# A change to a kernel

A Trainium2 kernel in raw Bass. Each change is traced through the code before it is run; then its result is given, and at the end why.

## The inputs

From the reference program:

~~~python
D_MODEL = 1024
BATCH = 1
SEQ = 256
DEPTH = 1
DEC_BATCH = 8
DEC_SEQ = 1
PAST_LEN = 2048
PAGE_SIZE = 128
N_META = 16
RET_HEADS = 4
RET_DK = 128
RET_DV = 256
RET_QK = RET_HEADS * RET_DK
RET_V = RET_HEADS * RET_DV
CHUNK = 128
LEAD_PAD = (-N_META) % CHUNK
ROPE_BASE = 10000.0
POOL_WINDOWS = (2, 4, 8, 16)
POOL_GROUPS = 4
POOL_GROUP_DIM = D_MODEL // 8
POOL_WIDTH = POOL_GROUPS * POOL_GROUP_DIM
POOL_BUF = max(POOL_WINDOWS) - 1
N_EXPERTS = 32
TOP_K = 4
D_FF = D_MODEL
SWIGLU_LIMIT = 7.0
SWIGLU_ALPHA = 1.702
MOE_BLOCK = 128
EPS = 1e-6
IN_WIDTHS = (RET_QK, RET_QK, RET_V, RET_V, POOL_WIDTH, D_MODEL, D_MODEL)
IN_TOTAL = sum(IN_WIDTHS)
IN_SPLITS = tuple(int(s) for s in np.cumsum(IN_WIDTHS)[:-1])
kernel_name = "gated_retention_pool_moe_step"
_drawn_inputs = setup_inputs
def setup_inputs(seed: int = 0) -> dict:
    key = jax.random.key(seed)
    ks = jax.random.split(key, 24)
    f32 = jnp.float32
    nrm = lambda k, shape, s: jax.random.normal(k, shape, f32) * s
    return {
        "x_prompt": nrm(ks[0], (BATCH, SEQ, D_MODEL), 1.0),
        "x_sample": nrm(ks[1], (DEC_BATCH, DEC_SEQ, D_MODEL), 1.0),
        "state_ret": nrm(ks[2], (DEPTH, DEC_BATCH, RET_HEADS, RET_DK, RET_DV), 0.5),
        "state_pool": nrm(ks[3], (DEPTH, DEC_BATCH, POOL_BUF, POOL_WIDTH), 1.0),
        "meta_tokens": nrm(ks[4], (N_META, D_MODEL), 1.0),
        "norm_mix": 1.0 + nrm(ks[5], (DEPTH, D_MODEL), 0.05),
        "w_in": nrm(ks[6], (DEPTH, D_MODEL, IN_TOTAL), D_MODEL ** -0.5),
        "ret_gn": 1.0 + nrm(ks[7], (DEPTH, RET_V), 0.05),
        "pool_w": nrm(ks[8], (DEPTH, POOL_GROUPS, POOL_GROUP_DIM, POOL_GROUP_DIM), POOL_GROUP_DIM ** -0.5),
        "pool_scale": 1.0 + nrm(ks[9], (DEPTH, POOL_WIDTH), 0.05),
        "w_ret_branch": nrm(ks[10], (DEPTH, RET_V, D_MODEL), RET_V ** -0.5),
        "w_pool_branch": nrm(ks[11], (DEPTH, POOL_WIDTH, D_MODEL), POOL_WIDTH ** -0.5),
        "w_out": nrm(ks[12], (DEPTH, D_MODEL, D_MODEL), D_MODEL ** -0.5),
        "norm_ffn": 1.0 + nrm(ks[13], (DEPTH, D_MODEL), 0.05),
        "w_router": nrm(ks[14], (DEPTH, D_MODEL, N_EXPERTS), D_MODEL ** -0.5),
        "b_router": nrm(ks[15], (DEPTH, N_EXPERTS), 0.01),
        "w_gate_up": nrm(ks[16], (DEPTH, N_EXPERTS, D_MODEL, 2 * D_FF), D_MODEL ** -0.5),
        "b_gate_up": nrm(ks[17], (DEPTH, N_EXPERTS, 2 * D_FF), 0.02),
        "w_down": nrm(ks[18], (DEPTH, N_EXPERTS, D_FF, D_MODEL), D_FF ** -0.5),
        "b_down": nrm(ks[19], (DEPTH, N_EXPERTS, D_MODEL), 0.02),
        "norm_final": 1.0 + nrm(ks[20], (D_MODEL,), 0.05),
    }
def setup_inputs(seed=0):
    import zlib
    import numpy as np
    out = dict(_drawn_inputs(seed))
    spreads = {}
    factors = {'b_gate_up': 5.648, 'b_down': 6.54}
    for name, (base, spread) in spreads.items():
        noise = np.random.default_rng([zlib.crc32(name.encode()), seed]).standard_normal(out[name].shape)
        drawn = base * np.exp(spread * noise) if base else spread * noise
        out[name] = __import__('jax').numpy.asarray(drawn.astype(out[name].dtype))
    for name, factor in factors.items():
        out[name] = (out[name] * factor).astype(out[name].dtype)
    return out
~~~

## The kernel

This version passes the check below. Parts that the changes do not touch are left out, as marked.

~~~python
from contextlib import ExitStack
import numpy as np
import concourse.bass as bass
from concourse import mybir
F32 = mybir.dt.float32
F32R = mybir.dt.float32r
I32 = mybir.dt.int32
U32 = mybir.dt.uint32
ALU = mybir.AluOpType
ACT = mybir.ActivationFunctionType
AX = mybir.AxisListType
P = 128
D = 1024
KD = D // P
WARM = 6
NPR, NS, NM = 256, 8, 16
NT = NPR + NS
NA = NT + NM
H, DK, DV = 4, 128, 256
PG = 4
WINDOWS = (2, 4, 8, 16)
PBUF = 15
NE = 32
# ... lines 24 to 31 left out
UNIT = 2048
SLOT = 2 * UNIT
RING = 8
RING_EARLY = 6
# ... lines 36 to 45 left out
V0, K0, Q0, P0, G0, GA0, GB0 = 0, 8, 12, 16, 20, 28, 36
# ... lines 47 to 76 left out
    last = 0
# ... lines 78 to 83 left out
MIX_SLOTS = 4
C_PB = N_IN // 2
# ... lines 86 to 136 left out
def build(nc, ins, outs):
    x_prompt, x_sample, state_ret, state_pool, meta = (
        ins[n] for n in ("x_prompt", "x_sample", "state_ret", "state_pool", "meta_tokens"))
    y_prompt, y_sample, ret_prompt, pool_prompt, ret_sample, pool_sample = outs
    with ExitStack() as ctx:
        def sem(name):
            return ctx.enter_context(nc.semaphore(name))
# ... lines 144 to 146 left out
        def msb(name, n):
            return sb(name, n, F32, mixer_only)
        ring = sb("ring", RING_EARLY * SLOT)
        def slot(s):
            if s < RING_EARLY:
                return ring[:, s * SLOT:(s + 1) * SLOT]
# ... lines 153 to 158 stand in the diff
            early[0] += n
            assert early[0] <= 8 * UNIT
            return ring[:, o:o + n]
        state_s = in_ring(4 * H * DV).rearrange("p (s h v) -> p s h v", s=4, h=H)
        k_only = in_ring(2 * DK).rearrange("p (s d) -> p s d", s=2)
        rope_x = in_ring(2 * NA).rearrange("p (s t) -> p s t", s=2)
        rope_y = in_ring(2 * NA).rearrange("p (s t) -> p s t", s=2)
        v_T = in_ring(2 * NA).rearrange("p (s t) -> p s t", s=2)
        hist = in_ring(PG * P)
        p_rows = in_ring(PG * P)
        q_only = in_ring(H * NS * 32).rearrange("p (h b c) -> p h b c", h=H, b=NS)
# ... lines 170 to 172 left out
        def const(name):
            o, w = CONST[name]
            return consts[:, o:o + w] if o < N_KEPT else mix_consts[:, o - N_KEPT:o - N_KEPT + w]
        ident, ones = const("ident"), const("ones")
# ... lines 177 to 179 left out
        params = sb("params", 28 + 16 * NE)
        norm_mix, gn_w, pool_scale, norm_ffn = (params[:, a:b] for a, b in ((0, 8), (8, 16), (16, 20), (20, 28)))
        b_gu = params[:, 28:28 + 16 * NE].rearrange("p (e m) -> p e m", e=NE)
        small = sb("small", 136)
        stats = small[:, 0:24].rearrange("p (h s) -> p h s", h=H)
        moments = small[:, 24:32].rearrange("p (h s) -> p h s", h=H)
        spread = small[:, 32:36]
        sumsq, rms, rstd = small[:, 40:44], small[:, 44:47], small[:, 48:51]
# ... lines 188 to 201 left out
        u_T = msb("u_T", KD * NA).rearrange("p (k t) -> p k t", k=KD)
# ... lines 203 to 205 left out
        win_all = msb("win", 2 * (NM + NPR))
        assert KD * NA + vk.shape[1] + N_CONST - N_KEPT + PG * (NM + NPR) + 2 * (NM + NPR) >= (RING - RING_EARLY) * SLOT
        x_kept = msb("x_kept", KD * NA).rearrange("p (k t) -> p k t", k=KD)
        qk = msb("qk", H * NT + H * NA)
        q_T = qk[:, 0:H * NT].rearrange("p (h t) -> p h t", h=H)
        k_T = qk[:, H * NT:].rearrange("p (h t) -> p h t", h=H)
        gate_a = qk[:, 0:KD * NT].rearrange("p (k t) -> p k t", k=KD)
        tok = vk[:, 0:3 * D].rearrange("p (t d) -> p t d", t=3)
        v_tok = vk[:, 0:2 * D].rearrange("p (t v) -> p t v", t=2)
        k_tok = vk[:, 2 * D:2 * D + 2 * H * DK].rearrange("p (t d) -> p t d", t=2)
        small_rows = vk[:, 2 * D + 2 * H * DK:]
        v_few, k_few, k_meta = small_rows[:, 0:DV], small_rows[:, DV:DV + DK], small_rows[:, DV + DK:]
        o_s = normed[:, 2, 0:DV]
# ... lines 219 to 225 stand in the diff
        ret_s = rs.rearrange("p (s h v) -> p s h v", s=2, h=H)
        sc = msb("sc", 2 * H * P)
        scores = sc.rearrange("p (c h i) -> p c h i", c=2, h=H)
        qd_all = msb("qd", 2 * H * P)
        qd = qd_all.rearrange("p (c h i) -> p c h i", c=2, h=H)
        match = qd_all[:, 0:3 * TOPK * NE].rearrange("p (t j e) -> p t j e", t=3, j=TOPK)
        pool_w = msb("pool_w", PG * P).rearrange("p (g e) -> p g e", g=PG)
# ... lines 233 to 239 stand in the diff
        late_ring = sb("late_ring", (RING - RING_EARLY) * SLOT)
        x_T = sb("x_T", KD * P).rearrange("p (k j c) -> p k j c", k=KD, j=2)
        act_T = sb("act_T", 2 * KD * CAP).rearrange("p (j k c) -> p j k c", j=2, k=KD)
        h_raw = sb("h_raw", 2 * D).rearrange("p (j f) -> p j f", j=2)
        hg, hu, hs = (sb(n, KD * CAP).rearrange("p (m c) -> p m c", m=KD) for n in ("hg", "hu", "hs"))
        out_hi, out_lo = sb("out_hi", D, F32R), sb("out_lo", D, F32R)
        one_hot, pair_hot, gated = (sb(n, 3 * P).rearrange("p (t j c) -> p t j c", t=3, j=2)
                                    for n in ("one_hot", "pair_hot", "gated"))
        w_final = sb("w_final", D)
        b_dn = sb("b_dn", D)
# ... lines 250 to 258 left out
        psum = ctx.enter_context(nc.psum_tensor("psum", [P, 8, 512], F32))
# ... lines 260 to 264 left out
        x_in = [sem(f"x_in{t}") for t in range(3)]
        ident_in, consts_in, rows_in, hist_in, misc_in, final_in = (
            sem(n) for n in ("ident_in", "consts_in", "rows_in", "hist_in", "misc_in", "final_in"))
        wmix_in = [sem(f"wmix_in{s}") for s in range(MIX_SLOTS)]
        state_in = [sem(f"state_in{s}") for s in range(4)]
# ... lines 270 to 279 stand in the diff
            sem(n) for n in ("pooled_ready", "k_only_ready", "k_meta_ready", "few_cleared"))
        outer_read, o_s_ready, ret_out = sem("outer_read"), sem("o_s_ready"), sem("ret_out")
        spread_ready, spread_rooted = sem("spread_ready"), sem("spread_rooted")
# ... lines 283 to 289 stand in the diff
                             "place_ready"))
        dve_step, act_step, pool_step = sem("dve_step"), sem("act_step"), sem("pool_step")
        used, half_done = sem("used"), sem("half_done")
        one_hot_ready, pair_hot_ready, gated_ready, gathered, x_ready = (
            sem(n) for n in ("one_hot_ready", "pair_hot_ready", "gated_ready", "gathered", "x_ready"))
        raw_ready, hidden_turned, hidden_took, silu_ready, act_ready = (
            sem(n) for n in ("raw_ready", "hidden_turned", "hidden_took", "silu_ready", "act_ready"))
        gate_biased, gate_clipped, up_clipped = sem("gate_biased"), sem("gate_clipped"), sem("up_clipped")
        down_half, out_ready, out_split, hot_ready = (sem(n) for n in ("down_half", "out_ready", "out_split", "hot_ready"))
        gates_turned, g_T_ready, g_b_ready, scattered, y_added = (
            sem(n) for n in ("gates_turned", "g_T_ready", "g_b_ready", "scattered", "y_added"))
        gated_turned = sem("gated_turned")
        y_first_ready = sem("y_first_ready")
        bias_in, last_in = sem("bias_in"), [sem(f"last_in{i}") for i in range(3)]
        later_in = [sem(f"later_in{i}") for i in range(3)]
        x_second_ready, zeros_ready = sem("x_second_ready"), sem("zeros_ready")
        y_whole, y_kept, y_returned, y_restored = (sem(n) for n in ("y_whole", "y_kept", "y_returned", "y_restored"))
        ffn_in, b_gu_in, gates_ready = (sem(n) for n in ("ffn_in", "b_gu_in", "gates_ready"))
        y_full, y_sq, y_summed, y_weighted, y_rms, y_rstd, y_ready, y_s_ready = (
            sem(n) for n in ("y_full", "y_sq", "y_summed", "y_weighted", "y_rms", "y_rstd", "y_ready", "y_s_ready"))
        class Steps:
            def __init__(self, eng, s):
                self.eng, self.s, self.n, self.base = eng, s, 0, 0
            def __call__(self, ins):
                self.n += 1
                ins.then_inc(self.s, 1)
                return ins
            def wait(self):
                self.eng.wait_ge(self.s, self.n + self.base)
# ... lines 319 to 338 left out
        def load_chunk(sp, chunks, p, c, b=0):
            j, part, k = chunks[c]
            s = chunk_slot(chunks, c, b)
            if part == "gu":
                e = 2 * (0 if chunks is HEAD else p) + j
                src = gu_w[bass.ds(e, 1), :, k, :].rearrange("a p f -> p (a f)")
                sp.dma_start(slot(s), src).then_inc(expert_in[s], 16)
                return
            e, h = 2 * (p - 1 + j) + k % 2, k // 2
            if chunks is not LAST:
                src = dn_w[bass.ds(e, 1), :, h, :].rearrange("a p f -> p (a f)")
                sp.dma_start(slot(s), src).then_inc(expert_in[s], 16)
                return
            final = c == len(LAST) - 1
            for i, n in [(i, 1) for i in range(4)] if final else ((0, 2), (2, 2)):
                for x in range(2):
                    to = chunk_slot(chunks, c - 1 + x, b)
                    src = dn_w[bass.ds(e - 1 + x, 1), :, h, i * D:(i + n) * D].rearrange("a p f -> p (a f)")
                    sp.dma_start(slot(to)[:, i * D:(i + n) * D], src).then_inc(
# ... lines 358 to 360 left out
        def _(sp):
# ... lines 362 to 365 left out
            for t in range(2):
                sp.dma_start(tok[:, t, :], x_prompt[0, t * P:(t + 1) * P, :]).then_inc(x_in[t], 16)
            sp.wait_ge(cleared, 2)
            sp.dma_start(tok[0:NS, 2, :], x_sample.rearrange("b s d -> (b s) d")).then_inc(x_in[2], 16)
            sp.dma_start(tok[NS:NS + NM, 2, :], meta).then_inc(x_in[2], 16)
            def mix_chunk(i):
                kind, c = CHUNKS[i]
                s = i % MIX_SLOTS
                if i >= MIX_SLOTS:
                    sp.wait_ge(tile_done, last_tile(i - MIX_SLOTS) + 1)
                dst = unit(8 + s)
                if kind == "in":
# ... lines 378 to 383 stand in the diff
                else:
                    src = (w_ret if kind == "ret" else w_out)[:, :, c * 256:c * 256 + 256]
                    dst = dst.rearrange("p (k n) -> p k n", k=KD)
# ... lines 387 to 395 stand in the diff
            for s in range(4):
                sp.wait_ge(state_out[s], 32)
            sp.wait_ge(stored, 16 * 3)
            for s in range(2, 4):
                load_chunk(sp, HEAD, None, s)
            for i in range(C_PB, len(CHUNKS)):
                mix_chunk(i)
            sp.wait_ge(dve_took, T_OUT - T_YB)
            for s in range(RING_EARLY, RING):
                load_chunk(sp, HEAD, None, s)
            for s in range(2):
                sp.wait_ge(tile_done, last_tile(len(CHUNKS) - MIX_SLOTS + 2 * s + 1) + 1)
                load_chunk(sp, HEAD, None, 4 + s)
            def stream(r, chunks, p, b=0):
                for c in range(len(chunks)):
                    if chunks is LAST and chunks[c][1] == "dn" and chunks[c][2] % 2 == 0:
                        continue
                    sp.wait_ge(used, chunk_number(r, chunks, p, c) - RING + 1)
# ... lines 414 to 417 left out
            sp.wait_ge(passes_ready, 1)
# ... lines 419 to 428 left out
            sp.wait_ge(y_first_ready, 1)
            sp.dma_start(y_prompt[0, 0:P, :], normed[:, 0, :]).then_inc(y_out, 16)
            sp.wait_ge(y_s_ready, 1)
            sp.dma_start(y_sample.rearrange("b s d -> (b s) d"), normed[0:NS, 2, :]).then_inc(y_out, 16)
            sp.wait_ge(y_out, 16 * 3)
            sp.wait_ge(stored, 16 * 3)
            sp.wait_ge(ret_out, 16)
            for s in range(4):
                sp.wait_ge(state_out[s], 32)
        @block.gpsimd
        def _(pool):
            step = Steps(pool, pool_step)
            nc.gpsimd.memset(small[:, 0:4], 1.0).then_inc(cleared, 1)
            nc.gpsimd.memset(y_sums, 0.0).then_inc(zeroed, 1)
            nc.gpsimd.memset(tok[:, 2, :], 0.0).then_inc(cleared, 1)
            nc.gpsimd.memset(place[:, :, :], FAR).then_inc(zeroed, 1)
            nc.gpsimd.memset(k_few[:, :], 0.0).then_inc(few_cleared, 1)
            nc.gpsimd.memset(q_only[:, :, :, :], 0.0).then_inc(few_cleared, 1)
            pool.wait_ge(wmix_in[0], 16)
# ... lines 448 to 453 stand in the diff
            pool.dma_start(w_router, ins["w_router"].rearrange("l (k p) e -> p (l k) e", p=P)).then_inc(misc_in, 16)
            pool.dma_start(b_router[:, :], ins["b_router"].broadcast_to([P, NE])).then_inc(misc_in, 16)
            pool.dma_start(ffn_pairs.rearrange("p (k i) -> p k i", i=2),
                           ins["norm_ffn"].rearrange("l (k p i) -> p (l k) i", p=P, i=2)).then_inc(ffn_in, 16)
            pool.dma_start(pool_sample[0, :, 0:PBUF - 1, :], state_pool[0, :, 1:PBUF, :]).then_inc(stored, 16)
            def only_k(b):
                if b >= 2:
                    pool.wait_ge(aux_done, AUX_AT[("outer", b - 2)] + 1)
                nc.gpsimd.tensor_scalar(k_only[:, b % 2], k_few, const("of_row")[:, b:b + 1], None,
                                        ALU.mult).then_inc(k_only_ready, 1)
            pool.wait_ge(consts_in, 32)
            pool.wait_ge(aux_took, AUX_AT[("k", 3)] + 1)
            nc.gpsimd.tensor_scalar(k_meta, k_few, const("meta_dec"), None, ALU.mult).then_inc(k_meta_ready, 1)
# ... lines 467 to 469 left out
            for g, w in enumerate(WINDOWS):
                pool.wait_ge(act_took, P0 + g + 1)
                src, lag = p_ext[:, g], 1
                for i in range(g + 1):
                    dst = win[:, i % 2]
                    step(nc.gpsimd.tensor_tensor(dst[:, 2 * lag - 1:n], src[:, 2 * lag - 1:n],
                                                 src[:, lag - 1:n - lag], ALU.add))
                    step.wait()
                    src, lag = dst, 2 * lag
# ... lines 479 to 481 left out
                step.wait()
                step(nc.gpsimd.tensor_scalar(hist_sum[:, g], hist_sum[:, g], 1.0 / w, None, ALU.mult))
                step(nc.gpsimd.tensor_tensor(pooled[:, g, 0:NPR], src[:, NM:n], p_ext[:, g, NM:n], ALU.subtract))
                step.wait()
                nc.gpsimd.tensor_tensor(pooled[:, g, NPR:NT], hist_sum[:, g], p_s[:, g],
                                        ALU.subtract).then_inc(pooled_ready, 1)
            pool.wait_ge(params_ready, 1)
            pool.wait_ge(misc_in, 3 * 16)
            nc.gpsimd.tensor_tensor(w_router, w_router, norm_ffn.rearrange("p (k e) -> p k e", e=1).broadcast_to(
                [P, KD, NE]), ALU.mult).then_inc(router_ready, 1)
# ... lines 492 to 507 left out
            pool.dma_start(pool_sample[0, :, PBUF - 1, :], p_rows[32:32 + NS, :]).then_inc(stored, 16)
# ... lines 509 to 514 left out
            pool.dma_start(b_dn[0:NE, :], ins["b_down"].rearrange("l e d -> (l e) d")).then_inc(bias_in, 16)
            pool.dma_start(w_final[:, :], ins["norm_final"].rearrange("(a d) -> a d", a=1).broadcast_to([P, D])).then_inc(
                final_in, 16)
        @block.tensor
        def _(pe):
            mm = pe.matmul
            def aux(a):
# ... lines 522 to 525 left out
                if kind == "v":
                    j = a[1]
                    pe.wait_ge(act_took, V0 + j + 1)
                    src = v_T[:, j % 2]
# ... lines 530 to 532 left out
                elif kind == "k":
                    j = a[1]
                    pe.wait_ge(roped, j + 1)
                    src = k_T[:, j]
# ... lines 537 to 549 left out
                elif kind == "s_meta":
                    pe.wait_ge(k_meta_ready, 1)
                    for h in range(H):
                        few = slice(32 * h, 32 * h + NS + NM)
# ... lines 554 to 579 left out
                elif kind == "outer":
                    b = a[1]
                    pe.wait_ge(k_only_ready, b + 1)
                    for h in range(H):
                        few = slice(32 * h, 32 * h + NS + NM)
# ... lines 585 to 612 left out
            def add_last_logits():
                d = KD - 1
                pe.wait_ge(dve_took, T_OUT + d - T_YB + 1)
                for t in (0, 2, 1):
                    c0, n = TILES[t]
                    last = mm(psum[0:n, 3, t * NE:(t + 1) * NE], y_T[:, d, c0:c0 + n], w_router[:, d], start=False,
                              stop=False)
                last.then_inc(logits_done, 1)
            def add_squares(of, final):
                for t in range(3):
                    last = mm(psum[:, 3, 3 * NE + t:3 * NE + t + 1], of[:, t * P:(t + 1) * P], ones[:, 0:1], start=False,
                              stop=final and t == 2)
                return last
            pe.wait_ge(few_cleared, 1)
# ... lines 627 to 647 stand in the diff
                o = psum[:, n % 3]
                if n < N_IN:
# ... lines 650 to 656 stand in the diff
                        pe.wait_ge(misc_in, 3 * 16)
                    g = n - T_POOL
                    pe.wait_ge(pooled_ready, g + 1)
                    mm(o[:, 0:NT], pool_w[:, g], pooled[:, g], start=True, stop=True).then_inc(tile_done, 1)
                    continue
                elif n < T_YA:
                    d = n - T_YB
                    i, cols, x, width, nk = C_PB + d // 4, (d % 4) * P, pooled, NT, PG
                    w = unit(8 + i % MIX_SLOTS).rearrange("p (k n) -> p k n", k=PG)
                    if d == 0:
                        pe.wait_ge(act_took, T_YB)
                else:
                    d = n - (T_YA if n < T_OUT else T_OUT)
                    i = (C_RET if n < T_OUT else C_OUT) + d // 2
                    cols, width, nk = (d % 2) * P, NT, KD
                    x = z_T if n < T_OUT else gate_a
                    w = unit(8 + i % MIX_SLOTS).rearrange("p (k n) -> p k n", k=KD)
                    if n == T_YA:
# ... lines 675 to 689 stand in the diff
                        add_parts((0, 1, 2, 3))
# ... lines 691 to 696 stand in the diff
                    read_state(n - 25)
            fold_parts()
            pe.wait_ge(y_squared, KD - 1)
            add_squares(squares_sum, False)
            add_last_logits()
            pe.wait_ge(y_squared, KD)
            add_squares(squares_last, True).then_inc(squares_summed, 1)
            for t, (c0, n) in enumerate(TILES):
                for d in range(KD):
                    last = pe.transpose(banks((4, 6, 0)[t], 2)[0:n, d * P:(d + 1) * P], y_T[:, d, c0:c0 + n], ident)
# ... lines 707 to 716 left out
            mm(psum[:, 2, 2 * NE:3 * NE], ones, chosen[:, 1], start=False, stop=True).then_inc(placed, 1)
# ... lines 718 to 974 left out
                finish(passes)
        @block.scalar
        def _(act_e):
            step = Steps(act_e, act_step)
# ... lines 979 to 997 stand in the diff
                if n < K0:
                    if n >= 2:
                        act_e.wait_ge(aux_done, AUX_AT[("v", n - 2)] + 1)
                    last = nc.scalar.copy(v_T[:, n % 2], ps[:, 0:NA])
                elif n < P0:
                    j = n - K0
                    if j >= 2:
                        act_e.wait_ge(roped, j - 1)
                    w = NA if n < Q0 else NT
                    nc.scalar.copy(rope_y[0:64, j % 2, 0:w], ps[64:128, 0:w])
# ... lines 1008 to 1020 left out
                elif n < N_IN:
                    if n == GB0:
                        act_e.wait_ge(aux_done, AUX_AT[("outer", NS - 1)] + 1)
# ... lines 1024 to 1028 left out
                if n in ROOT_AFTER:
# ... lines 1030 to 1032 left out
                    A(spread[:, 0:heads], moments[:, 0:heads, 1], ACT.Sqrt, bias=const("eps")[:, 0:1]).then_inc(
# ... lines 1034 to 1036 left out
            nc.scalar.copy(logit_parts[:, :], psum[:, 7, 0:NT]).then_inc(parts_took, 1)
            act_e.wait_ge(squares_summed, 1)
            A(rms, psum[:, 3, 3 * NE:3 * NE + 3], ACT.Sqrt, bias=const("eps")[:, 0:1], scale=1.0 / D).then_inc(rms_done, 1)
            act_e.wait_ge(zeroed, 6)
            act_e.wait_ge(rstd_ready, 2)
            for t, (_, n) in enumerate(TILES):
                act_e.wait_ge(y_turned, t + 1)
                A(normed[0:n, t], banks((4, 6, 0)[t], 2)[0:n], ACT.Copy, scale=rstd[0:n, t:t + 1]).then_inc(xn_ready, 1)
            def exponents():
                act_e.wait_ge(neg_ready, 1)
                for t, (_, n) in enumerate(TILES):
                    A(expd[0:n, t], logits[0:n, t], ACT.Exp, bias=neg_top[0:n, t:t + 1]).then_inc(exp_ready, 1)
                A(sumsq[0:1, 0:1], sumsq[0:1, 0:1], ACT.Silu).then_inc(out_split, 1)
            def take_hidden(r, p, j, last):
                act_e.wait_ge(half_done, NE * r + 2 * p + j + 1)
                nc.scalar.copy(h_raw[:, j, 0:512], psum[:, 2 * j]).then_inc(raw_ready, 1)
                act_e.wait_ge(used, last + 1)
                nc.scalar.copy(h_raw[:, j, 512:D], psum[:, 2 * j + 1]).then_inc(raw_ready, 1)
            def silu(r, p, j):
                act_e.wait_ge(gate_clipped, NE * r + 2 * p + j + 1)
                A(hs[:, :, :], hg[:, :, :], ACT.Silu, scale=ALPHA).then_inc(silu_ready, 1)
            def take_gates(r, p, bank, gate):
                act_e.wait_ge(gated_turned, NPAIR * r + p + 1)
                A(g_T[:, :], psum[:, bank, 0:NT], ACT.Copy, accum_out=gate).then_inc(g_T_ready, 1)
            def take_down(r, p, last, gate):
                act_e.wait_ge(down_half, NPAIR * r + p + 1)
                act_e.wait_ge(g_T_ready, NPAIR * r + p + 1)
                A(out_hi[:, 0:512], psum[:, 4], ACT.Copy, scale=gate).then_inc(out_ready, 1)
                act_e.wait_ge(used, last + 1)
                A(out_hi[:, 512:D], psum[:, 5], ACT.Copy, scale=gate).then_inc(out_ready, 1)
# ... lines 1067 to 1069 left out
            def one_pass(r, known=None):
# ... lines 1071 to 1073 left out
                nc.scalar.copy(g_b[0:NE, :], psum[0:NE, 3, 0:NT]).then_inc(g_b_ready, 1)
# ... lines 1075 to 1098 left out
            def finish(passes):
                for i, (n, t) in enumerate(Y_HALVES):
# ... lines 1101 to 1103 left out
                    A(y_squares[t][0:rows_n, c], y_tok(t)[0:rows_n, c], ACT.Square,
                      accum_out=y_sums[0:rows_n, 3 * n + t:3 * n + t + 1]).then_inc(y_sq, 1)
                act_e.wait_ge(y_summed, 1)
                A(rms, y_sum, ACT.Sqrt, bias=const("eps")[:, 0:1], scale=1.0 / D).then_inc(y_rms, 1)
                act_e.wait_ge(y_weighted, 6)
                act_e.wait_ge(y_rstd, 1)
                A(normed[:, 1], normed[:, 1], ACT.Copy, scale=rstd[:, 1:2]).then_inc(y_ready, 1)
# ... lines 1111 to 1115 left out
            with act_e.Else():
                with act_e.Fori(0, NPASS - 1) as past:
                    r = past + 1
                    with act_e.If(passes > r):
                        act_e.wait_ge(y_whole, r)
                        for t, (_, n) in enumerate(TILES):
                            nc.scalar.copy(y_rows[t][0:n], y_tok(t)[0:n]).then_inc(y_kept, 1)
# ... lines 1123 to 1125 left out
        def _(dve):
            V = nc.vector
            step = Steps(dve, dve_step)
            def aux(a):
                i = AUX_AT[a]
                dve.wait_ge(aux_done, i + 1)
                kind, bank = a[0], AUX_BANKS[a][0]
# ... lines 1133 to 1142 stand in the diff
                    V.tensor_scalar(k_tok[:, :, c], ps[:, 0:2 * P].rearrange("p (t c) -> p t c", t=2),
                                    const("k_dec")[:, j:j + 1], None, ALU.mult)
                    if j == 0:
                        dve.wait_ge(few_cleared, 1)
                    last = V.tensor_copy(k_few[32 * j:32 * j + NS + NM], ps[0:NS + NM, 2 * P:3 * P])
                elif kind == "b_gu":
                    last = V.tensor_copy(params[:, 28:28 + 512].rearrange("p (r i) -> p i r", i=4),
                                         ps.rearrange("p (i r) -> p i r", i=4))
                elif kind == "hist":
                    for g, w in enumerate(WINDOWS):
# ... lines 1153 to 1177 left out
                elif kind == "z_s":
# ... lines 1179 to 1182 left out
                    step.wait()
# ... lines 1184 to 1190 left out
            def group_norm(i, ps, heads):
                for h in range(heads):
                    step(V.bn_stats(stats[:, h], ps[:, h * DV:(h + 1) * DV]))
                step.wait()
                for h in range(heads):
                    last = V.bn_aggr(moments[:, h], stats[:, h])
                last.then_inc(spread_ready, 1)
                dve.wait_ge(spread_rooted, i + 1)
                step(V.reciprocal(spread[:, 0:heads], spread[:, 0:heads]))
                step.wait()
                for h in range(heads):
# ... lines 1202 to 1230 stand in the diff
                    dve.wait_ge(act_took, n + 1)
                    if j == 0:
                        dve.wait_ge(consts_in, 32)
                    s = DK ** -0.5 if j < H else 1.0
                    w = NA if j < H else NT
                    x, y = rope_x[:, j % 2, 0:w], rope_y[:, j % 2, 0:w]
                    step(V.scalar_tensor_tensor(x, x, s, const("cos")[:, 0:w], ALU.mult, ALU.mult))
                    step(V.scalar_tensor_tensor(y, y, s, const("sin")[:, 0:w], ALU.mult, ALU.mult))
                    step.wait()
                    if j < H:
                        V.tensor_tensor(k_T[:, j], x, y, ALU.add).then_inc(roped, 1)
                    else:
# ... lines 1243 to 1247 left out
                        V.tensor_tensor(q_T[:, h], x[:, 0:NT], y[:, 0:NT], ALU.add).then_inc(roped, 1)
                        if h == H - 1:
                            dve.wait_ge(roped, 8)
                elif T_YB <= n < T_YA:
# ... lines 1252 to 1254 left out
                    V.tensor_tensor(gate_b[:, d], psum[:, n % 3, 0:NT], gate_b[:, d], ALU.mult).then_inc(dve_took, 1)
                elif T_YA <= n:
# ... lines 1257 to 1261 left out
                    step.wait()
                    V.tensor_tensor(gate_a[:, d], gate_a[:, d], gate_b[:, d], ALU.add).then_inc(dve_took, 1)
                for a in AUX_AFTER[n]:
                    aux(a)
                if n == 33:
                    dve.wait_ge(outer_read, NS)
                    group_norm(2, psum[:, 3, 0:DV], 1).then_inc(o_s_ready, 1)
            for n in range(T_OUT, T_END):
# ... lines 1270 to 1273 left out
                V.tensor_tensor(y_T[:, d], psum[:, n % 3, 0:NT], x_kept[:, d, 0:NT], ALU.add).then_inc(dve_took, 1)
                dve.wait_ge(dve_took, n - T_YB + 1)
                if 0 < d < KD - 1:
                    step(V.tensor_tensor(squares_last[:, 0:NT], y_T[:, d], y_T[:, d], ALU.mult))
                    step.wait()
                    V.tensor_tensor(squares_sum[:, 0:NT], squares_sum[:, 0:NT], squares_last[:, 0:NT], ALU.add).then_inc(y_squared, 1)
                    dve.wait_ge(y_squared, d + 1)
                else:
                    V.tensor_tensor((squares_last if d else squares_sum)[:, 0:NT], y_T[:, d], y_T[:, d], ALU.mult).then_inc(y_squared, 1)
            dve.wait_ge(rms_done, 2)
            V.reciprocal(rstd, rms).then_inc(rstd_ready, 1)
            dve.wait_ge(rstd_ready, 2)
# ... lines 1286 to 1289 left out
            step.wait()
            for t, (_, n) in enumerate(TILES):
                step(V.max(top[0:n, t], logits[0:n, t]))
            step.wait()
            for t, (_, n) in enumerate(TILES):
                step(V.max_index(top_i[0:n, t], top[0:n, t], logits[0:n, t]))
            step.wait()
# ... lines 1297 to 1376 left out
            def bias(e, m0):
# ... lines 1378 to 1498 left out
def kernel(**inputs):
# ... lines 1500 to 1505 left out
    ins = {n[3:]: nc.dram_tensor(n, a.shape, F32, kind="ExternalInput").ap() for n, a in arrays.items()}
# ... lines 1507 to 1510 left out
~~~

## The check

Each version is built for the chip and then run in the instruction-level simulator with its race detector on. The run must end, and the outputs must be finite and agree with the reference within bounds. A version can fail by a data race, a semaphore race, a deadlock, NaN or inf, wrong values, a read of memory that it has not written, or a refusal by the build. The simulator fills memory that was never written with NaN and refuses most reads of bytes that still belong to an earlier tile.

## Change 1, to the kernel above

~~~diff
--- before.py
+++ after.py
@@ -153,6 +153,8 @@
             return late_ring[:, (s - RING_EARLY) * SLOT:(s - RING_EARLY + 1) * SLOT]
         def unit(u):
             return ring[:, u * UNIT:(u + 1) * UNIT]
+        x_raw = ring[:, 0:KD * NA].rearrange("p (k t) -> p k t", k=KD)
+        assert KD * NA <= SLOT
         early = [4 * UNIT]
         def in_ring(n):
             o = early[0]
@@ -219,7 +221,6 @@
         gate_b = vk[:, 0:KD * NT].rearrange("p (k t) -> p k t", k=KD)
         p_ext = p_ext_all.rearrange("p (g t) -> p g t", g=PG)
         win = win_all.rearrange("p (s t) -> p s t", s=2)
-        rstd_row = win_all[:, 0:NA]
         pooled = msb("pooled", PG * NT).rearrange("p (g t) -> p g t", g=PG)
         rs = msb("rs", 2 * H * DV)
         rows = rs[:, 0:D]
@@ -233,7 +234,9 @@
         w_router = msb("w_router", KD * NE).rearrange("p (k e) -> p k e", k=KD)
         b_router = msb("b_router", NE)
         logit_parts = msb("logit_parts", NT)
-        squares = qk[:, D:2 * D]
+        first_stats = msb("first_stats", 36 + 6)
+        row_stats = first_stats[:, 0:36].rearrange("p (t n s) -> p t n s", t=3, n=2)
+        row_moments = first_stats[:, 36:42].rearrange("p (t s) -> p t s", t=3)
         squares_last, squares_sum = (sc[:, a:a + 3 * P] for a in (0, 3 * P))
         both_squares = sc[:, 0:6 * P]
         mixer_only.close()
@@ -270,10 +273,13 @@
         state_out = [sem(f"state_out{s}") for s in range(4)]
         expert_in = [sem(f"expert_in{s}") for s in range(RING)]
         stored, y_out = sem("stored"), sem("y_out")
-        cleared, sq_done, rms_done, rstd_ready, rstd_turned, rstd_row_ready = (
-            sem(n) for n in ("cleared", "sq_done", "rms_done", "rstd_ready", "rstd_turned", "rstd_row_ready"))
+        cleared, sq_done, rms_done, rstd_ready, rstd_turned = (
+            sem(n) for n in ("cleared", "sq_done", "rms_done", "rstd_ready", "rstd_turned"))
         params_turned, params_ready, x_turned, u_ready, kept = (
             sem(n) for n in ("params_turned", "params_ready", "x_turned", "u_ready", "kept"))
+        norm_in, norm_turned, norm_ready, few_turned, raw_scaled, few_scaled, first_half_in = (
+            sem(n) for n in ("norm_in", "norm_turned", "norm_ready", "few_turned", "raw_scaled", "few_scaled",
+                             "first_half_in"))
         tile_done, act_took, dve_took = sem("tile_done"), sem("act_took"), sem("dve_took")
         aux_done, aux_took, roped = sem("aux_done"), sem("aux_took"), sem("roped")
         pooled_ready, k_only_ready, k_meta_ready, few_cleared = (
@@ -283,7 +289,7 @@
         zeroed = sem("zeroed")
         y_squared, y_turned, xn_ready, router_ready, totals_done = (
             sem(n) for n in ("y_squared", "y_turned", "xn_ready", "router_ready", "totals_done"))
-        squares_summed, sq_few = sem("squares_summed"), sem("sq_few")
+        squares_summed = sem("squares_summed")
         parts_done, parts_took = sem("parts_done"), sem("parts_took")
         logits_done, neg_ready, exp_ready, chosen_ready, placed, passes_ready, place_ready = (
             sem(n) for n in ("logits_done", "neg_ready", "exp_ready", "chosen_ready", "placed", "passes_ready",
@@ -378,6 +384,9 @@
                     cols = PROJ[c] * P
                     src = w_in[:, :, cols:cols + 2 * P]
                     dst = dst.rearrange("p (k n) -> p k n", k=KD)
+                    if i == 0:
+                        sp.dma_start(dst[:, 0:KD // 2], src[:, 0:KD // 2]).then_inc(first_half_in, 16)
+                        dst, src = dst[:, KD // 2:], src[:, KD // 2:]
                 elif kind == "pb":
                     src = w_pb[:, :, c * 512:c * 512 + 512]
                     dst = dst.rearrange("p (k n) -> p k n", k=PG)
@@ -387,9 +396,11 @@
                 sp.dma_start(dst, src).then_inc(wmix_in[s], 16)
             for i in range(C_PB):
                 mix_chunk(i)
-                if i == 1:
+                if i == MIX_SLOTS - 1:
                     sp.dma_start(mix_consts[:, :], ins["consts"][:, N_KEPT:]).then_inc(consts_in, 16)
                     sp.dma_start(consts[:, EARLY:], ins["consts"][:, EARLY:N_KEPT]).then_inc(consts_in, 16)
+                if i == MIX_SLOTS + 3:
+                    sp.wait_ge(u_ready, KD)
                 if i in (MIX_SLOTS + 3, MIX_SLOTS + 5):
                     load_chunk(sp, HEAD, None, (i - MIX_SLOTS - 3) // 2)
             sp.wait_ge(o_s_ready, 1)
@@ -448,6 +459,7 @@
             bg = ins["b_gate_up"].rearrange("l e (m p) -> (l e m) p", p=4 * P)
             pool.dma_start(rows[:, P:5 * P], bg).then_inc(b_gu_in, 16)
             pool.dma_start(hist[0:NS * PBUF, :], state_pool.rearrange("l b t c -> (l b t) c")).then_inc(hist_in, 16)
+            pool.wait_ge(wmix_in[MIX_SLOTS - 1], 16)
             for b in range(4):
                 pool.dma_start(state_s[:, b], state_ret[0, b].rearrange("h d v -> d h v")).then_inc(state_in[b], 16)
             pool.dma_start(pool_w, ins["pool_w"].rearrange("l g c e -> c (l g) e")).then_inc(misc_in, 16)
@@ -627,21 +639,31 @@
             for _ in range(WARM):
                 mm(psum[:, 7, 0:P], k_few, k_few, start=True, stop=True)
             pe.wait_ge(ident_in, 16)
-            for t in range(3):
-                pe.wait_ge(x_in[t], 32 if t == 2 else 16)
+            few = NS + NM
+            for t in range(2):
+                pe.wait_ge(x_in[t], 16)
                 for k in range(KD):
-                    last = pe.transpose(psum[:, k, t * P:(t + 1) * P], tok[:, t, k * P:(k + 1) * P], ident)
-                    if t == 2:
+                    last = pe.transpose(psum[:, 4 + k // 2, (2 * (k % 2) + t) * P:(2 * (k % 2) + t + 1) * P],
+                                        tok[:, t, k * P:(k + 1) * P], ident)
+                    if t == 1:
                         last.then_inc(x_turned, 1)
-            pe.wait_ge(kept, 1)
-            pe.wait_ge(rstd_ready, 1)
-            for t, n in enumerate((P, P, NS + NM)):
-                last = mm(psum[:, 0, t * P:t * P + n], rstd[:, t:t + 1].broadcast_to([P, P]), ident[:, 0:n], start=True,
-                          stop=True)
-            last.then_inc(rstd_turned, 1)
-            pe.wait_ge(rows_in, 4 * 16)
-            pe.wait_ge(kept, 2)
-            pe.transpose(psum[:, 1, 0:28], rows[0:28, 0:P], ident[0:28, 0:28]).then_inc(params_turned, 1)
+                if t == 0:
+                    pe.wait_ge(norm_in, 16)
+                    pe.transpose(psum[:, 2, 0:KD], rows[0:KD, 0:P], ident[0:KD, 0:KD]).then_inc(norm_turned, 1)
+            pe.wait_ge(x_in[2], 32)
+            for k in range(KD):
+                last = pe.transpose(psum[:, 3, k * few:(k + 1) * few], tok[0:few, 2, k * P:(k + 1) * P],
+                                    ident[0:few, 0:few])
+            last.then_inc(few_turned, 1)
+            def turn_roots():
+                pe.wait_ge(kept, 5)
+                pe.wait_ge(rstd_ready, 1)
+                for t, n in enumerate((P, P, few)):
+                    last = mm(psum[:, 3, t * P:t * P + n], rstd[0:n, t:t + 1].broadcast_to([n, P]), ident[0:n, 0:n],
+                              start=True, stop=True)
+                last.then_inc(rstd_turned, 1)
+                pe.wait_ge(rows_in, 3 * 16)
+                pe.transpose(psum[:, 3, 384:384 + 28], rows[0:28, 0:P], ident[0:28, 0:28]).then_inc(params_turned, 1)
             for n in range(T_END):
                 if n >= 3:
                     wait_taken(pe, n - 3)
@@ -650,7 +672,7 @@
                     i, width = n // 2, (NA if n < Q0 or P0 <= n < G0 else NT)
                     w = unit(8 + i % MIX_SLOTS).rearrange("p (k n) -> p k n", k=KD)
                     cols = (n % 2) * P
-                    x, nk = u_T, KD
+                    x, nk = x_raw if n < K0 else u_T, KD
                 elif n < T_YB:
                     width, nk = NT, 1
                     if n == T_POOL:
@@ -675,15 +697,20 @@
                         pe.wait_ge(aux_took, AUX_AT[("z", 7)] + 1)
                     if n == T_OUT:
                         pe.wait_ge(dve_took, T_OUT - T_YB)
-                pe.wait_ge(wmix_in[i % MIX_SLOTS], 16 * (i // MIX_SLOTS + 1))
-                if n == 0:
-                    pe.wait_ge(rstd_row_ready, 1)
-                if n == 1:
-                    pe.wait_ge(params_ready, 1)
-                    pe.wait_ge(kept, KD)
+                if n > 0:
+                    pe.wait_ge(wmix_in[i % MIX_SLOTS], 16 * (i // MIX_SLOTS + 1))
+                else:
+                    pe.wait_ge(first_half_in, 16)
+                    pe.wait_ge(few_scaled, 1)
+                if n == 2:
+                    pe.wait_ge(norm_ready, 1)
+                if n == K0:
+                    pe.wait_ge(u_ready, KD)
                 for k in range(nk):
                     if n == 0:
-                        pe.wait_ge(u_ready, k + 1)
+                        if k == KD // 2:
+                            pe.wait_ge(wmix_in[0], 16)
+                        pe.wait_ge(raw_scaled, k + 1)
                     last = mm(o[:, 0:width], w[:, k, cols:cols + P], x[:, k, 0:width], start=k == 0, stop=k == nk - 1)
                     if n == T_OUT + 4 and k == nk // 2 - 1:
                         pe.wait_ge(router_ready, 1)
@@ -691,6 +718,8 @@
                     if n == T_OUT + 7 and k == nk // 2 - 1:
                         add_parts((4, 5, 6)).then_inc(parts_done, 1)
                 last.then_inc(tile_done, 1)
+                if n == 0:
+                    turn_roots()
                 for a in AUX_AFTER[n]:
                     aux(a)
                 if 25 <= n < 25 + NS:
@@ -979,19 +1008,18 @@
             A = nc.scalar.activation
             act_e.dma_start(consts[:, 0:EARLY], ins["consts"][:, 0:EARLY]).then_inc(ident_in, 16)
             for o, name, n in ((0, "norm_mix", 8), (8, "ret_gn", 8), (16, "pool_scale", 4), (20, "norm_ffn", 8)):
-                act_e.dma_start(rows[o:o + n, 0:P], ins[name].rearrange("l (a p) -> (l a) p", p=P)).then_inc(rows_in, 16)
+                act_e.dma_start(rows[o:o + n, 0:P], ins[name].rearrange("l (a p) -> (l a) p", p=P)).then_inc(
+                    rows_in if o else norm_in, 16)
             act_e.wait_ge(cleared, 1)
             step(A(small[:, 1:2], small[:, 0:1], ACT.Sqrt))
-            for t in range(2):
-                act_e.wait_ge(x_in[t], 16)
-                A(squares, tok[:, t], ACT.Square, accum_out=sumsq[:, t:t + 1]).then_inc(sq_done, 1)
-                act_e.wait_ge(sq_done, t + 1)
-            act_e.wait_ge(sq_few, 1)
-            act_e.wait_ge(ident_in, 16)
-            A(rms, sumsq[:, 0:3], ACT.Sqrt, bias=const("eps")[:, 0:1], scale=1.0 / D).then_inc(rms_done, 1)
+            act_e.wait_ge(norm_ready, 1)
             for k in range(KD):
                 act_e.wait_ge(x_turned, k + 1)
-                nc.scalar.copy(x_kept[:, k], psum[:, k, 0:NA]).then_inc(kept, 1)
+                A(x_raw[:, k, 0:NPR], psum[:, 4 + k // 2, (k % 2) * NPR:(k % 2 + 1) * NPR], ACT.Copy,
+                  scale=norm_mix[:, k:k + 1]).then_inc(raw_scaled, 1)
+            act_e.wait_ge(ident_in, 16)
+            act_e.wait_ge(sq_done, 1)
+            A(rms, sumsq[:, 0:3], ACT.Sqrt, bias=const("eps")[:, 0:1]).then_inc(rms_done, 1)
             for n in range(T_YB):
                 act_e.wait_ge(tile_done, n + 1)
                 ps = psum[:, n % 3]
@@ -1133,10 +1161,11 @@
                 ps = banks(bank)
                 if kind == "v":
                     c = slice(a[1] * P, (a[1] + 1) * P)
-                    V.tensor_copy(v_tok[:, :, c], ps[:, 0:2 * P].rearrange("p (t c) -> p t c", t=2))
+                    V.tensor_tensor(v_tok[:, :, c], ps[:, 0:2 * P].rearrange("p (t c) -> p t c", t=2),
+                                    rstd[:, 0:2].rearrange("p (t c) -> p t c", c=1).broadcast_to([P, 2, P]), ALU.mult)
                     h, v = a[1] // 2, a[1] % 2
-                    last = V.tensor_copy(v_few[32 * h:32 * h + NS + NM, v * P:(v + 1) * P],
-                                         ps[0:NS + NM, 2 * P:3 * P])
+                    last = V.tensor_scalar(v_few[32 * h:32 * h + NS + NM, v * P:(v + 1) * P],
+                                           ps[0:NS + NM, 2 * P:3 * P], rstd[0:NS + NM, 2:3], None, ALU.mult)
                 elif kind == "k":
                     j = a[1]
                     c = slice(j * P, (j + 1) * P)
@@ -1202,29 +1231,45 @@
                     last = V.tensor_scalar(normed[:, i, h * DV:(h + 1) * DV], ps[:, h * DV:(h + 1) * DV],
                                            moments[:, h, 0:1], spread[:, h:h + 1], ALU.subtract, ALU.mult)
                 return last
-            dve.wait_ge(x_in[2], 32)
+            few = NS + NM
+            for t in range(2):
+                dve.wait_ge(x_in[t], 16)
+                for n in range(2):
+                    step(V.bn_stats(row_stats[:, t, n], tok[:, t, n * 512:(n + 1) * 512]))
+                if t == 0:
+                    dve.wait_ge(norm_turned, 1)
+                    V.tensor_copy(norm_mix, psum[:, 2, 0:KD]).then_inc(norm_ready, 1)
+            dve.wait_ge(norm_ready, 1)
+            dve.wait_ge(few_turned, 1)
+            V.tensor_tensor(x_raw[:, :, NPR:NA], psum[:, 3, 0:KD * few].rearrange("p (k c) -> p k c", k=KD),
+                            norm_mix.rearrange("p (k c) -> p k c", c=1).broadcast_to([P, KD, few]),
+                            ALU.mult).then_inc(few_scaled, 1)
             for n in range(2):
-                step(V.bn_stats(stats[:, 2 + n], tok[:, 2, n * 512:(n + 1) * 512]))
-            step.wait()
-            step(V.bn_aggr(moments[:, 0], stats[:, 2:4].rearrange("p n s -> p (n s)")))
-            step.wait()
-            step(V.tensor_tensor(moments[:, 1, 0:1], moments[:, 0, 0:1], moments[:, 0, 0:1], ALU.mult))
-            step.wait()
-            step(V.tensor_tensor(moments[:, 1, 0:1], moments[:, 1, 0:1], moments[:, 0, 1:2], ALU.add))
-            step.wait()
-            V.tensor_scalar(sumsq[:, 2:3], moments[:, 1, 0:1], float(D), None, ALU.mult).then_inc(sq_few, 1)
+                step(V.bn_stats(row_stats[:, 2, n], tok[:, 2, n * 512:(n + 1) * 512]))
+            step.wait()
+            for t in range(3):
+                step(V.bn_aggr(row_moments[:, t], row_stats[:, t].rearrange("p n s -> p (n s)")))
+            step.wait()
+            step(V.tensor_tensor(sumsq[:, 0:3], row_moments[:, :, 0], row_moments[:, :, 0], ALU.mult))
+            step.wait()
+            V.tensor_tensor(sumsq[:, 0:3], sumsq[:, 0:3], row_moments[:, :, 1], ALU.add).then_inc(sq_done, 1)
+            V.tensor_copy(x_kept[:, :, NPR:NA], psum[:, 3, 0:KD * few].rearrange("p (k c) -> p k c", k=KD)).then_inc(
+                kept, 1)
+            for k in range(0, KD, 2):
+                dve.wait_ge(x_turned, k + 2)
+                V.tensor_copy(x_kept[:, k:k + 2, 0:NPR], psum[:, 4 + k // 2].rearrange("p (k c) -> p k c", k=2)).then_inc(
+                    kept, 1)
             dve.wait_ge(rms_done, 1)
             V.reciprocal(rstd, rms).then_inc(rstd_ready, 1)
+            dve.wait_ge(params_turned, 1)
+            V.tensor_copy(params[:, 8:28], psum[:, 3, 384 + 8:384 + 28]).then_inc(params_ready, 1)
             dve.wait_ge(rstd_turned, 1)
-            V.tensor_copy(rstd_row, psum[:, 0, 0:NA]).then_inc(rstd_row_ready, 1)
-            dve.wait_ge(params_turned, 1)
-            V.tensor_copy(params[:, 0:28], psum[:, 1, 0:28]).then_inc(params_ready, 1)
-            dve.wait_ge(rstd_row_ready, 1)
-            dve.wait_ge(params_ready, 1)
             for k in range(KD):
-                dve.wait_ge(kept, k + 1)
-                V.scalar_tensor_tensor(u_T[:, k], x_kept[:, k], norm_mix[:, k:k + 1], rstd_row, ALU.mult,
-                                       ALU.mult).then_inc(u_ready, 1)
+                dve.wait_ge(raw_scaled, k + 1)
+                if k == 0:
+                    dve.wait_ge(few_scaled, 1)
+                V.tensor_tensor(u_T[:, k], x_raw[:, k], psum[:, 3, 0:NA], ALU.mult).then_inc(u_ready, 1)
+            dve.wait_ge(rstd_ready, 1)
             for n in range(T_OUT):
                 if K0 <= n < P0:
                     j = n - K0
~~~

### Trace

1. Hunks in order.
- `x_raw` is `ring[:, 0:KD*NA]`, 8×280 = 2240 words, inside slot 0.
- `rstd_row` and `squares` go; `first_stats` (42 words) holds `row_stats` and `row_moments`.
- New semaphores: `norm_in`, `norm_turned`, `norm_ready`, `few_turned`, `raw_scaled`, `few_scaled`, `first_half_in`. Removed: `rstd_row_ready`, `sq_few`.
- SP: chunk 0 is split in two DMAs; the consts load moves to i = 3; `u_ready >= 8` precedes the slot 0 load.
- Pool: waits for `wmix_in[3]` before the state loads.
- PE: prompt transposes go to banks 4–7, norm_mix to bank 2, the few rows to bank 3; `turn_roots` writes bank 3 after tile 0.
- PE tiles n < K0 read `x_raw`, with new waits.
- ACT: norm_mix lands on `norm_in`; scaled copies from banks 4–7 into `x_raw` increment `raw_scaled`.
- DVE aux "v": multiplies by `rstd`.
- DVE prologue: statistics, `x_raw` few columns, `x_kept` copies from banks 3–7, `u_T` from `x_raw` and bank 3.

2. Layout of banks 4–7. For chunk k and tile t the transpose writes bank 4+k//2, columns (2(k%2)+t)·128. Bank 4 holds k=0 at 0:256 and k=1 at 256:512. Bank 7 holds k=6 and k=7 the same way. ACT reads `(k % 2) * NPR:(k % 2 + 1) * NPR`, which matches. DVE reads the whole bank as (2, 256), also matching. The indices are right.

3. PE write against ACT read in one bank. `x_turned` is incremented only when t = 1, once per k, so its value is k+1 after transpose (t=1, k). ACT does `act_e.wait_ge(x_turned, k + 1)` and then reads bank 4+k//2.
- k=0: at `x_turned` = 1 ACT reads bank 4, columns 0:256. The next PE instruction, (t=1, k=1), writes bank 4, columns 384:512.
- k=2: at 3 ACT reads bank 5 while (t=1, k=3) writes bank 5.
- k=6: at 7 ACT reads bank 7 while (t=1, k=7) writes bank 7.
- Odd k: both writers of the bank are complete.

Does another wait hold ACT's k=0 read behind (t=1, k=1)? ACT's only other waits before the loop are `cleared >= 1` and `norm_ready >= 1`. `norm_ready` follows `norm_turned`, which PE raises after the t=0 transposes, before any t=1 transpose. PE has no wait between (1,0) and (1,1). So the read and the write are unordered. The bytes differ, but both accesses cover all 128 partitions of one bank. The Trainium skill, "PSUM — Partial Sum Buffer", states that a different address in the same bank and quadrant still collides, a TensorE write against a ScalarE read included. The old layout gave each k its own bank. This is an unordered same-bank pair, and it appears four times.

4. ACT read against DVE read. DVE does `dve.wait_ge(x_turned, k + 2)` and copies bank 4+k//2 into `x_kept`. That wait orders DVE after PE only. Is it ordered after ACT's reads of the same bank? DVE's earlier waits are `x_in`, `norm_turned`, `norm_ready`, `few_turned` and its own steps. Its first wait on `raw_scaled` comes in the `u_T` loop, after these copies. Its `rms_done` wait, which would follow ACT's copies in ACT's queue, also comes after them. ACT waits on nothing from DVE between `norm_ready` and `sq_done`, and `sq_done` comes after its eight copies. The same skill page counts a ScalarE read with a VectorE read of one bank and quadrant as a collision. Banks 4 to 7 each carry such an unordered pair.

5. Does the run stall before reaching these accesses? ACT needs `norm_ready`. DVE raises it after `x_in[0]` and `norm_turned`. PE raises `norm_turned` after `few_cleared`, `ident_in`, `x_in[0]` and `norm_in`, all fed by memsets or DMAs without upstream waits. ACT issues the `norm_in` DMA at its start. The chain completes and the k=0 read is reached.

6. Bank 2. PE writes columns 0:8, DVE reads after `norm_turned`, and tile 2 overwrites only after `pe.wait_ge(norm_ready, 1)`. ACT reads `norm_mix` after `norm_ready`, and DVE waits on it before the multiply. The later copy is narrowed to `params[:, 8:28]`, so `norm_mix` is not rewritten. Ordered throughout.

7. Bank 3. The few transposes write 8×24 = 192 columns, and DVE reads them after `few_turned`. `kept` gets 1 + 4 = 5 increments, all from DVE. `turn_roots` waits for `kept >= 5` and `rstd_ready`, so it follows both DVE reads. It writes columns 0:128, 128:256 and 256:280, then 384:412 after `rows_in >= 48`, which three DMAs now supply. DVE waits for `params_turned` before any further read of bank 3, so PE's writes are complete. A later PE write to bank 3 by an aux step would need ordering after `u_ready`; `AUX_BANKS` is left out, so that stays open.

8. Cycle through `turn_roots`. Tile 0 needs `first_half_in`, `few_scaled`, `raw_scaled` 1..8 and `wmix_in[0]`. `few_scaled` follows `few_turned`, raised before tile 0. `rstd_ready` needs `rms_done`, which ACT raises after its copies and `sq_done`. ACT waits for `tile_done` only afterwards. `u_ready` = 8 needs `rstd_turned`, raised after tile 0. SP's wait at i = 7 follows `tile_done` waits for chunks 0–3 only, and tile 8 waits for `u_ready` itself. No cycle appears in the printed lines.

9. `x_raw` against slot 0. SP loads slot 0 at i = 7, after `mix_chunk(7)` waits for the last tile of chunk 3. With `i = n // 2` that is tile 7, the last PE reader of `x_raw`. `u_ready >= 8` covers DVE's reads. The `in_ring` buffers start at 4·UNIT = 8192, clear of words 0:2240.

10. Arithmetic and operands. `sumsq` is now mean² + variance, the mean of squares, so dropping `scale=1.0 / D` is consistent. The v tiles lack `rstd`, which the aux step applies per token partition after `dve.wait_ge(rstd_ready, 1)`. Tile 2 rows 24:128 are zero from the memset, giving a finite root through eps. Each new DVE instruction has one PSUM tensor input. In the `v_few` line, `rstd[0:24, 2:3]` and the PSUM input both start at partition 0. `wmix_in[0]` still gets one increment of 16 per chunk. The pool's `rows` DMA touches columns P:5P, disjoint from `rows[0:8, 0:P]`.

11. Weighing. Counts, values and liveness hold in the printed lines. The faults are in steps 3 and 4: unordered accesses by two engines to one PSUM bank. The ordering is missing on every schedule. The first met should be ACT's k=0 read of bank 4 against the transpose (t=1, k=1), or the reverse pair, followed by the ACT and DVE reads of banks 4–7. The version would pass only if the detector tracked bytes and not banks, since the columns in step 3 are disjoint and step 4 involves only reads. The forecast is a PSUM bank conflict.

Verdict before the run: it fails with a data race (chance of passing: 22 in 100).

### Result

The version failed with a data race.

~~~text
PsumBankConflict: PSUM bank conflict (core 0): Activation READ(psum) and the earlier PE WRITE(psum) both use PSUM bank 4, partitions 0-31, and nothing orders them: the earlier instruction is PE instruction #17 and engine Activation is only synchronized with PE instructions through #16.
Prior Instruction I-913 :  PE Matmult out=[dt.float32@psum_set+2432:[[4096, 128], [1, 128]]] in=[dt.float32@consts_set:[[524, 128], [1, 128]], dt.float32@vk_set+1152:[[3584, 128], [1, 128]]] start_tensor_calc=True stop_tensor_calc=True is_transpose=True tile_size=(128, 128) tile_position=(0, 0)  update:S[x_turned]++1
Current Instruction I-5011 : ACT Activation wait:S[x_turned]>=1 out=[dt.float32@ring_set:[[24576, 128], [1, 256]]] in=[dt.float32@psum_set+2048:[[4096, 128], [1, 256]], 0, dt.float32@params_set:[[540, 128], [1, 1]], 0] func=ActivationFunctionType.Copy  update:S[raw_scaled]++1
~~~

## Trying a fix

Steps 3 and 4 found this. PE #17, I-913, writes bank 4 from column 384 as `x_turned` becomes 2; ACT I-5011 reads columns 0:256 after only 1. ACT must wait for both chunks, and DVE's `x_kept` copies must follow both ACT reads of each bank.

~~~diff
--- before.py
+++ after.py
@@ -1015,5 +1015,5 @@
             act_e.wait_ge(norm_ready, 1)
             for k in range(KD):
-                act_e.wait_ge(x_turned, k + 1)
+                act_e.wait_ge(x_turned, 2 * (k // 2) + 2)
                 A(x_raw[:, k, 0:NPR], psum[:, 4 + k // 2, (k % 2) * NPR:(k % 2 + 1) * NPR], ACT.Copy,
                   scale=norm_mix[:, k:k + 1]).then_inc(raw_scaled, 1)
@@ -1258,4 +1258,5 @@
             for k in range(0, KD, 2):
                 dve.wait_ge(x_turned, k + 2)
+                dve.wait_ge(raw_scaled, k + 2)
                 V.tensor_copy(x_kept[:, k:k + 2, 0:NPR], psum[:, 4 + k // 2].rearrange("p (k c) -> p k c", k=2)).then_inc(
                     kept, 1)
~~~

ACT now reads a bank only after its last transpose, and DVE reads it only after both ACT copies, so every pair on banks 4 to 7 is ordered. ACT's copies need nothing from DVE after `norm_ready`, so no cycle arises, and the counts reach 8. The main risk is an auxiliary PE write to bank 3 during DVE's `u_T` reads; its bank table is left out. A pass is more likely than not. Chance of passing: 72 in 100.

The patched version passed the check.

The run shows that with both waits the detector refuses no pair on banks 4 to 7; that the ScalarE and VectorE reads there are ordered is read from the code. The patched version was not run on a chip. No run tested either hunk alone, and the DVE hunk's need rests on the code. The patch cures the fault. `dve.wait_ge(x_turned, k + 2)` is now implied by `raw_scaled`. Given up are ACT's even copies overlapping the next transpose and DVE's copies overlapping ACT's on one bank. The feared bank 3 conflict did not appear.

## Why change 1 failed

The deciding rule is that two engines must be ordered per PSUM bank and quadrant, not per address. The message enforces it, and the Trainium skill, "PSUM — Partial Sum Buffer", states it. Before the change the same ACT wait was safe because each k had its own bank, `psum[:, k]`.

A chip would be harmed when the accesses overlap: the skill page reports `PSUM_COLLISION`, status 1004, and mostly wrong data for colliding readers, even on disjoint columns.

The trace in hindsight. Step 3 decided it, and its reported pair holds. The message settles step 11's doubt for a write against a read: the detector tracks banks, not bytes. Step 4's ACT and DVE pair was not reported, since the run failed earlier; the patched version orders it, but no run shows whether the detector would have refused it.

Step 10 is false in "Each new DVE instruction has one PSUM tensor input": the new `bn_stats`, `bn_aggr` and `sumsq` instructions have none, and the true fact is at most one.

Steps 8 and 9 rested on the left-out `CHUNKS` and `last_tile`.

To carry over. When a change packs several outputs into one PSUM bank, check that every TensorE write into that bank and quadrant is ordered before or after each access of ScalarE or VectorE there, not only the write of the columns it reads. Check also that ScalarE and VectorE accesses to the same bank and quadrant, reads included, are ordered against each other.
